# A change to a kernel

A Trainium2 kernel in raw Bass. Each change is traced through the code before it is run; then its result is given, and at the end why.

## The inputs

From the reference program:

~~~python
D_MODEL = 1024
BATCH = 1
SEQ = 512
DEPTH = 2
DEC_BATCH = 8
DEC_SEQ = 1
PAST_LEN = 4096
PAGE_SIZE = 128
N_AB = (DEPTH + 1) // 2
N_C = DEPTH // 2
EPS = 1e-6
D_A = D_MODEL // 2
CONV_W = 31
H_B = 4
D_BV = D_MODEL // 2
D_BK = D_BV // 2
DK_B = D_BK // H_B
DV_B = D_BV // H_B
GATE_RANK = 16
GATE_TAU = 16.0
GLA_CHUNK = 64
D_IN_AB = 2 * D_A + 2 * D_BK + 2 * D_BV + GATE_RANK
H_C = 16
D_NOPE = 64
D_ROPE = 32
D_V = 64
R_Q = 384
R_KV = 256
D_IN_C = R_Q + R_KV + D_ROPE
ROPE_BASE = 10000.0
MLA_SCALE = (D_NOPE + D_ROPE) ** -0.5
Q_BLOCK = 128
H_P = 8
N_KEYS = 128
N_EXPERTS = N_KEYS * N_KEYS
D_KEY = 256
D_HALF = D_KEY // 2
TOPK = 16
PEER_BLOCK = 128
kernel_name = 'hybrid_conv_gla_mla_peer_step'
~~~

The reference program's inputs, by name, type and shape:

~~~text
x_prompt: float32 [1, 512, 1024]
x_sample: float32 [8, 1, 1024]
cache_ckv: float32 [1, 320, 128, 256]
cache_kpe: float32 [1, 320, 128, 32]
state_conv: float32 [1, 8, 30, 512]
state_gla: float32 [1, 8, 4, 64, 128]
page_table: int32 [8, 32]
ab_norm: float32 [1, 1024]
ab_w_in: float32 [1, 1024, 2576]
conv_w: float32 [1, 31, 512]
conv_b: float32 [1, 512]
conv_ln_g: float32 [1, 512]
conv_ln_b: float32 [1, 512]
gla_w_gate: float32 [1, 16, 256]
gla_b_gate: float32 [1, 256]
gla_head_g: float32 [1, 128]
ab_w_out: float32 [1, 1024, 1024]
c_norm: float32 [1, 1024]
c_w_in: float32 [1, 1024, 672]
c_q_norm: float32 [1, 384]
c_kv_norm: float32 [1, 256]
c_w_q_b: float32 [1, 384, 1536]
c_w_uk: float32 [1, 256, 16, 64]
c_w_uv: float32 [1, 256, 16, 64]
c_w_out: float32 [1, 1024, 1024]
ffn_norm: float32 [2, 1024]
peer_w_q: float32 [2, 1024, 2048]
peer_keys: float32 [2, 8, 2, 128, 128]
peer_u: float32 [2, 16384, 1024]
peer_v: float32 [2, 16384, 1024]
final_norm: float32 [1024]
~~~

## The kernel

This version passes the check below. Parts that the changes do not touch are left out, as marked.

~~~python
from contextlib import ExitStack
import itertools
import numpy as np
import concourse.bass as bass
from concourse import mybir
F32 = mybir.dt.float32
I32 = mybir.dt.int32
U32 = mybir.dt.uint32
ALU = mybir.AluOpType
ACT = mybir.ActivationFunctionType
AX = mybir.AxisListType
D_MODEL, SEQ, DEC_BATCH, PAST_LEN, PAGE = 1024, 512, 8, 4096, 128
# ... lines 13 to 28 left out
NP = PAST_LEN // PAGE
# ... lines 30 to 35 left out
def signals(nc, ctx, prefix):
    made = []
    def done():
        nc.clear_and_free_semaphores(made)
        nc.all_engine_barrier()
    def sem(name):
        made.append(nc.alloc_semaphore(prefix + name))
        return made[-1]
    ctx.callback(done)
    return sem
# ... lines 46 to 48 left out
def even_layer(nc, w, out, ident, x_sb):
    with ExitStack() as ctx:
        def sb(name, shape, dt=F32):
            return ctx.enter_context(nc.sbuf_tensor("a_" + name, shape, dt))
        sem = signals(nc, ctx, "a_")
# ... lines 54 to 82 left out
        eps = sb("eps", [128, 1])
# ... lines 84 to 139 left out
        ident_in, norm_in, small_in, state_in = sem("ident_in"), sem("norm_in"), sem("small_in"), sem("state_in")
        gates_in, qk_in, glu_in, vr_in, masks_in, w_out_in = (sem(n) for n in ("gates_in", "qk_in", "glu_in", "vr_in", "masks_in", "w_out_in"))
        tail_out, gla_out = sem("tail_out"), sem("gla_out")
        eps_set, consts, attn_zero, r_gained, ubuf_ready, ubuf_mul = (sem(n) for n in ("eps_set", "consts", "attn_zero", "r_gained", "ubuf_ready", "ubuf_mul"))
        ms_act, ms_dve, root_ready, inv_ready, xs_act, xs_dve, xT_ps, xT_ready = (sem(n) for n in (
# ... lines 145 to 154 left out
        conv_ready, conv_smp, mean_ps, xc_ready, sq_ready, var_ps, lnroot_ready, ln_ready, conv_out = (sem(n) for n in (
            "conv_ready", "conv_smp", "mean_ps", "xc_ready", "sq_ready", "var_ps", "lnroot_ready", "ln_ready", "conv_out"))
        tail_ps, tail_ready, y_ps, y_used, ys_ps, ys_ready = (sem(n) for n in ("tail_ps", "tail_ready", "y_ps", "y_used", "ys_ps", "ys_ready"))
        N_SMALL = 6
        block = ctx.enter_context(nc.Block())
        @block.sync
        def _(sp):
# ... lines 162 to 190 left out
        def _(pool):
# ... lines 192 to 228 left out
        def _(act):
# ... lines 230 to 359 left out
        def _(dve):
# ... lines 361 to 444 left out
            done = {}
# ... lines 446 to 563 left out
        def _(pe):
# ... lines 565 to 724 left out
            def sample_turned():
                pe.wait_ge(smp_b, 1)
                nc.tensor.transpose(ps[3][:, 512:640], b_smp[:], ident[:]).then_inc(bT_ps, 1)
# ... lines 728 to 735 left out
            def variance(b):
                pe.wait_ge(sq_ready, b + 1)
# ... lines 738 to 754 left out
            def out_conv(t):
# ... lines 756 to 759 left out
                last.then_inc(y_ps, 1)
            def out_sample():
                pe.wait_ge(y_used, 1)
# ... lines 763 to 830 left out
RING = 8
# ... lines 832 to 834 left out
NW = NT * H_P
AHEAD = 2
PAIR = 2 * H_P
HEADS_IN = 2
NQ_HEADS = 2 * H_P
END_ORDER = (0, 1, 2, 3, NT)
PAIR_NORM = PAIR - AHEAD - 1
def peer_layer(nc, w, layer, ident, x_sb, smp, shared, out):
    last_layer = layer == 1
    SMP_AT = NW if last_layer else H_P
    SMP_ROUTE = NW - 1 if last_layer else H_P - AHEAD
    SMP_X, SMP_HEADS = NW - 4, NW - 3
    ROUND_AT = PAIR - AHEAD
    NM = NW if last_layer else NW + AHEAD
    NEXT_X = NW - 5
    BEFORE = (TOPK * NW + H_P) * layer
    SMP_ROUTE_NO = SMP_AT
    SMP_SLOT = TOPK * SMP_AT
    ENDS = (0, NT, 1, 2, 3) if layer == 0 else (0, 1, 2, 3, NT)
    END_SLOTS = tuple(itertools.accumulate(H_P if t == NT else TOPK * H_P for t in ENDS))
    with ExitStack() as ctx:
        def sb(name, shape, dt=F32):
# ... lines 857 to 863 stand in the diff
        gain = sb("gain", [128, D_MODEL])
        eps = sb("eps", [128, 1])
        iota16 = sb("iota16", [128, TOPK])
        spread = sb("spread", [DEC_BATCH, 128])
# ... lines 868 to 896 left out
        ids = sb("ids", [128, AHEAD + 1, TOPK], U32)
        gates = sb("gates", [128, AHEAD + 1, TOPK])
# ... lines 899 to 908 left out
        acc = psum("acc", [128, D_MODEL])
        q_banks = psum("q_banks", [128, 2, 512])
        turn = psum("turn", [128, 512])
# ... lines 912 to 918 stand in the diff
        rt, early, looked, routed, routed_early, rel_ready, ex_ready, ex_inverse, gates_ready, smp_step = (sem(n) for n in (
            "rt", "early", "looked", "routed", "routed_early", "rel_ready", "ex_ready", "ex_inverse", "gates_ready", "smp_step"))
        rows_in = shared.rows_in
        dotted, gelud, gated_ready, diag_ready, rows_used, acc_used = (sem(n) for n in ("dotted", "gelud", "gated_ready", "diag_ready", "rows_used", "acc_used"))
        end_set, end_in, end_sq, end_root, end_inv, y_ready, y_out = (sem(n) for n in ("end_set", "end_in", "end_sq", "end_root", "end_inv", "y_ready", "y_out"))
        R_STEPS = 18
        SMP_SUM_AT = 8 if last_layer else 5
# ... lines 926 to 948 stand in the diff
            return m + (m >= SMP_AT)
        def head_of(m):
            return H_P * (m // PAIR) + m % PAIR if m % PAIR < H_P else None
# ... lines 952 to 956 left out
        def with_sample(i):
            return layer == 0 and i < H_P
# ... lines 959 to 961 left out
        def buffer_of(t):
            return x_n[:, (t + NT * layer) % 3, :]
        def kept(m):
            return (m + NW * layer) % (AHEAD + 1)
        def hooked(n, g):
            return n >= ROUND_AT if layer == 0 else n < SMP_X
        @block.sync
        def _(sp):
            steps = itertools.chain(att["sync"](sp), smp_att["sync"](sp))
            def load_head(i):
                of = 1 if i >= NQ_HEADS else layer
                sp.dma_start(w_q[:, i % HEADS_IN], w["w_q_heads"][of, :, i % H_P]).then_inc(w_q_in[i % HEADS_IN], 16)
                sp.dma_start(keys[:, i % HEADS_IN].rearrange("p c n -> p (c n)"), w["keysT"][of][:, D_KEY * (i % H_P):D_KEY * (i % H_P) + D_KEY]).then_inc(w_q_in[i % HEADS_IN], 16)
            if layer == 0:
                sp.dma_start(gain[:], w["ffn_norm"][layer:layer + 1, :].to_broadcast([128, D_MODEL])).then_inc(gain_in, 16)
                load_head(0)
                sp.dma_start(iota16[:], w["iota16"]).then_inc(small_in, 16)
                load_head(1)
                sp.dma_start(spread[:], w["spread8"]).then_inc(small_in, 16)
                sp.dma_start(own_row[:], w["own_row"]).then_inc(small_in, 16)
                sp.dma_start(low_half[:], w["low_half"]).then_inc(small_in, 16)
# ... lines 983 to 992 stand in the diff
                        load_head(i + HEADS_IN)
                    if layer == 0 and n == PAIR and g == 0:
                        sp.wait_ge(xn_ready, NT)
                        sp.dma_start(gain[:], w["ffn_norm"][1:2, :].to_broadcast([128, D_MODEL])).then_inc(gain_in, 16)
                    if last_layer and n == SMP_X - 1 and g == 4:
                        sp.wait_ge(s_ps, score_no(NW - 1) + 1)
                        load_head(NQ_HEADS)
                        load_head(NQ_HEADS + 1)
                    if last_layer and n == SMP_X and g == 1:
                        sp.wait_ge(smp_att["done"], 1)
                        for h in range(HEADS_IN, H_P - 1):
                            w_dst, k_dst = smp_head(h)[0:2]
                            sp.dma_start(w_dst, w["w_q_heads"][layer, :, h]).then_inc(smp_w_in, 16)
                            sp.dma_start(k_dst.rearrange("p c n -> p (c n)"), w["keysT"][layer][:, D_KEY * h:D_KEY * h + D_KEY]).then_inc(smp_w_in, 16)
                    if last_layer and n == SMP_HEADS and g == 2:
                        sp.wait_ge(smp_s_ps, 1)
                        sp.dma_start(w_q[:, 0], w["w_q_heads"][layer, :, H_P - 1]).then_inc(w_q_in[0], 16)
                        sp.dma_start(keys[:, 0].rearrange("p c n -> p (c n)"), w["keysT"][layer][:, D_KEY * (H_P - 1):D_KEY * H_P]).then_inc(w_q_in[0], 16)
                    if n >= 0 and hooked(n, g):
                        next(steps, None)
            for _ in steps:
                pass
            if last_layer:
# ... lines 1016 to 1019 left out
                for e, t in enumerate(END_ORDER):
                    sp.wait_ge(y_ready, e + 1)
                    dst = out["y_prompt"][0, 128 * t:128 * t + 128, :] if t < NT else out["y_sample"][:, 0, :]
                    sp.dma_start(dst, x_sb[0:rows_of(t), t, :]).then_inc(y_out, 16)
                sp.wait_ge(y_out, 16 * len(END_ORDER))
        @block.gpsimd
        def _(pool):
            nc.gpsimd.memset(eps[:], EPS).then_inc(zeroed, 1)
            nc.gpsimd.memset(qT_smp[:], 0.0).then_inc(zeroed, 1)
            nc.gpsimd.memset(rstd[:], 1.0).then_inc(zeroed, 1)
            nc.gpsimd.memset(end_rstd[:], 1.0).then_inc(end_set, 1)
            if layer == 0:
                nc.gpsimd.memset(smp["cqT"][:], 0.0).then_inc(zeroed, 1)
                nc.gpsimd.memset(smp["self_m"][:], NEG_MASK).then_inc(zeroed, 1)
            else:
                nc.gpsimd.memset(xT[:, :, 256:288], 0.0).then_inc(zeroed, 1)
            def gather(slot, at, of=layer):
                if slot >= RING:
                    pool.wait_ge(rows_used, slot - RING + 1)
                nc.gpsimd.indirect_dma_start(out=rows[:, slot % RING, :], out_offset=None, in_=w[f"peer_uv{of}"],
                                             in_offset=bass.IndirectOffsetOnAxis(ap=at, axis=0)).then_inc(rows_in[slot % RING], 16)
# ... lines 1041 to 1061 left out
            if layer == 0:
                pool.wait_ge(routed, route_no(NW) + 1)
# ... lines 1064 to 1066 left out
        def _(act):
            steps = itertools.chain(att["scalar"](act), smp_att["scalar"](act))
            def square(t):
                n = rows_of(t)
                act.wait_ge(zeroed, 3)
                dst = buffer_of(t) if t < NT else x_smp[0:n, :]
                nc.scalar.activation(dst, x_sb[0:n, t, :], ACT.Square, scale=D_MODEL ** -0.5, accum_out=rstd[0:n, t:t + 1]).then_inc(sq_ready, 1)
            def roots(cols, squares):
                act.wait_ge(sq_ready, squares)
                nc.scalar.activation(rstd[:, cols], rstd[:, cols], ACT.Sqrt, bias=eps[:]).then_inc(root_ready, 1)
            def xT_out(t):
                for r in range(2):
                    act.wait_ge(xT_ps, 2 * t + r + 1)
                    if t >= 2:
                        act.wait_ge(q_ps, query_part(H_P * (t // 2) - 1) + 1)
                    nc.scalar.copy(xT[:, 4 * r:4 * r + 4, 128 * (t % 2):128 * (t % 2) + 128], turn[:, :].rearrange("p (k n) -> p k n", k=4)).then_inc(xT_ready, 1)
            def smp_xT_out():
                act.wait_ge(smp_xT_ps, 1)
                nc.scalar.copy(xT[:, :, 256:256 + DEC_BATCH], turn[:, 0:KC * DEC_BATCH].rearrange("p (k n) -> p k n", k=KC)).then_inc(smp_xT, 1)
            def smp_spread_out(b):
                act.wait_ge(smp_spread, b + 1)
                nc.scalar.copy(x_smp[:, 512 * b:512 * b + 512], turn[:, :]).then_inc(smp_full, 1)
            def q_out(i, part):
# ... lines 1090 to 1098 left out
                if twins:
                    u, j = divmod(i % H_P, 4)
                    if i % H_P == 0:
                        act.wait_ge(zeroed, 3)
# ... lines 1103 to 1124 left out
            def smp_q_turned(h):
                act.wait_ge(smp_qT_ps, h + 1)
                u, j = divmod(h, 4)
                if h == 0:
                    act.wait_ge(zeroed, 3)
# ... lines 1130 to 1266 left out
        def _(dve):
# ... lines 1268 to 1397 left out
            def add_to_x(done):
                t = ENDS[done]
                dve.wait_ge(rows_used, END_SLOTS[done])
                if t == NT:
# ... lines 1402 to 1404 left out
                    last.then_inc(acc_used, 1)
# ... lines 1406 to 1410 left out
                last.then_inc(acc_used, 1)
# ... lines 1412 to 1421 left out
            if layer == 0:
# ... lines 1423 to 1428 left out
                dve.wait_ge(small_in, 96)
# ... lines 1430 to 1440 left out
            for n in range(NW):
# ... lines 1442 to 1445 left out
                if n % H_P == 0 and n:
                    dve.wait_ge(xn_ready, t + 1)
                for g in range(GROUPS):
# ... lines 1449 to 1455 left out
                    if layer == 0 and n == NEXT_X and g == 2:
                        inverse(3, slice(0, 2))
                        dve.wait_ge(gain_in, 32)
                        for t in range(2):
                            nc.vector.scalar_tensor_tensor(out=buffer_of(NT + t), in0=x_sb[:, t, :], scalar=rstd[:, t:t + 1], in1=gain[:], op0=ALU.mult, op1=ALU.mult).then_inc(xn_ready, 1)
# ... lines 1461 to 1503 left out
        def _(pe):
            steps = itertools.chain(att["tensor"](pe), smp_att["tensor"](pe))
            def transpose_x(t):
                pe.wait_ge(xn_ready, t + 1)
                for r in range(2):
                    if t or r:
                        pe.wait_ge(xT_ready, 2 * t + r)
                    if t == 2 and r == 0 and layer == 0:
                        pe.wait_ge(smp_full, 2)
                    for k in range(4):
                        at = 512 * r + 128 * k
                        last = nc.tensor.transpose(turn[:, 128 * k:128 * k + 128], buffer_of(t)[:, at:at + 128], ident[:])
                    last.then_inc(xT_ps, 1)
            def smp_transpose_x():
                pe.wait_ge(smp_x, 1)
                pe.wait_ge(xT_ready, 4 * layer + 4)
                for k in range(KC):
                    last = nc.tensor.transpose(turn[:, DEC_BATCH * k:DEC_BATCH * k + DEC_BATCH], x_smp[0:DEC_BATCH, 128 * k:128 * k + 128], ident[0:DEC_BATCH, 0:DEC_BATCH])
                last.then_inc(smp_xT_ps, 1)
            def smp_spread_x(b):
                pe.wait_ge(small_in, 96)
# ... lines 1525 to 1527 left out
                nc.tensor.matmul(turn[:, :], spread[:], x_smp[0:DEC_BATCH, 512 * b:512 * b + 512], start=True, stop=True).then_inc(smp_spread, 1)
            def queries(i, part):
                p, h = divmod(i, H_P)
                no = i + 2 * (part == "late") if i < 2 else query_part(i)
# ... lines 1532 to 1538 stand in the diff
                for c in range(2):
                    for k in range(KC):
                        last = nc.tensor.matmul(q_banks[:, c, lo:hi], w_q[:, i % HEADS_IN, k, 128 * c:128 * c + 128], xT[:, k, lo:hi], start=(k == 0), stop=(k == KC - 1))
                last.then_inc(q_ps, 1)
            def scores(m):
# ... lines 1544 to 1548 left out
                for c in range(2):
                    last = nc.tensor.matmul(s_bank[:, c], qT[:, c, 128 * late:128 * late + 128], keys[:, i % HEADS_IN, c, :], start=True, stop=True)
                last.then_inc(s_ps, 1)
            def smp_queries(h):
                w_of, _, ready, count = smp_head(h)
# ... lines 1554 to 1556 left out
                else:
                    pe.wait_ge(smp_xT, 1)
                    pe.wait_ge(zeroed, 4)
                    pe.wait_ge(s_ready, score_no(NW - 1) + 1)
# ... lines 1561 to 1564 left out
            def smp_turn_queries(h):
# ... lines 1566 to 1568 left out
                else:
                    pe.wait_ge(small_in, 96)
# ... lines 1571 to 1583 left out
            def experts(slot, done, first, end):
                if first and done:
                    pe.wait_ge(acc_used, done)
# ... lines 1587 to 1617 left out
            for n in range(NW):
# ... lines 1619 to 1624 left out
                for g in range(GROUPS):
# ... lines 1626 to 1639 left out
                    if last_layer and n == SMP_X and g == 4:
                        smp_transpose_x()
                    h = 4 * (n - SMP_HEADS) + g // 2
                    if last_layer and 0 <= h < H_P and g % 2 == 0:
                        smp_queries(h)
                    if last_layer and 0 <= h < H_P and g % 2 == 1:
                        smp_turn_queries(h)
                    if last_layer and 0 < h <= H_P and g % 2 == 0:
                        smp_scores(NQ_HEADS + h - 1)
# ... lines 1649 to 1654 left out
            if SMP_AT == NW:
                sample_slots()
            for _ in steps:
                pass
PAST_PIECE, PAST_PIECES = 8, NP // 8
ROW = PAST_PIECE * (R_KV + D_ROPE)
class Shared:
# ... lines 1662 to 1668 stand in the diff
        return self.made[name]
def sample_buffers(nc, ctx):
    def sb(name, shape, dt=F32):
        return ctx.enter_context(nc.sbuf_tensor("smp_" + name, shape, dt))
    return {"row_ids": sb("row_ids", [128, DEC_BATCH * PAST_PIECES], I32),
# ... lines 1674 to 1680 stand in the diff
    ORDER = OLD + NEW
    NB = T0 + 2
    NK = 128 * NB
    PER_TILE, PER_HEAD = 8, 3
    FIRST = 1 + PER_TILE * len(ORDER)
    LEAD = 6
    HEADS_END = FIRST + LEAD + PER_HEAD * H_C
# ... lines 1688 to 1694 stand in the diff
    ck_at, k_at, tq_at, mask_at, end_at = itertools.accumulate((cq_at + 3 * 256, 2 * NK, 2 * NK, 2 * 256, NK))
    arena = sb("arena", [128, end_at])
    w_in = arena[:, 0:N_IN].rearrange("p (k n) -> p k n", k=KC)
    xs = arena[:, N_IN:N_IN + D_MODEL]
# ... lines 1699 to 1711 left out
    W_SLOTS = 4
    assert qx_at + W_SLOTS * KC * 256 <= mask_at
    assert arena_end <= Z_AT
# ... lines 1715 to 1732 left out
    w_in_in, small_in, old_in, xs_sq, root_ready, inv_ready, xs_ready, xT_ps, xT_ready, z_ps = (sem(n) for n in (
# ... lines 1734 to 1736 left out
    wqx_in, wuk_in, wuv_in, wout_in = sem("wqx_in"), sem("wuk_in"), sem("wuv_in"), [sem(f"wout_in{i}") for i in range(W_SLOTS)]
    v_ps, v_ready, k_ps, k_even, k_odd, q_ps, q_ready = (sem(n) for n in ("v_ps", "v_ready", "k_ps", "k_even", "k_odd", "q_ps", "q_ready"))
    s_ps, max_ready, e_ready, sum_inv, p_ready, pT_ps, pT_ready, pv_ps, o_used, y_ps, y_used = (sem(n) for n in (
# ... lines 1740 to 1769 left out
    def sync_steps(sp):
        sp.dma_start(w_in, w["c_w_in"][0].rearrange("(k p) n -> p k n", p=128)).then_inc(w_in_in, 16)
        sp.dma_start(kv_gain[:], w["c_kv_norm"].to_broadcast([128, R_KV])).then_inc(small_in, 16)
        for dst, name in ((sin2, "sin2"), (cos2, "cos2")):
            for j, t in enumerate(NEW):
                sp.dma_start(dst[:, j], w[name][:, t]).then_inc(small_in, 16)
        for dst, name in ((qn_col, "q_norm_cols"), (norm_col, "c_norm_cols")):
            sp.dma_start(dst[:], w[name]).then_inc(small_in, 16)
        sp.dma_start(mask, w["causal"][:, SEQ - NK:SEQ]).then_inc(small_in, 16)
        sp.dma_start(turn_q, w["turn_q"][:, :, 256 * rnd:256 * rnd + 256]).then_inc(small_in, 16)
# ... lines 1780 to 1796 left out
        def load_qx(a):
# ... lines 1798 to 1800 left out
            sp.dma_start(w_qx, w["w_qx"].rearrange("(k p) n -> p k n", p=128)[:, :, 256 * a:256 * a + 256]).then_inc(wqx_in, 16)
# ... lines 1802 to 1811 left out
        def load_out(q):
# ... lines 1813 to 1816 left out
            sp.dma_start(w_out[:, W_SLOTS - 1 - q], w["c_w_out"][0].rearrange("(k p) n -> p k n", p=128)[:, :, 256 * q:256 * q + 256]).then_inc(wout_in[q], 16)
# ... lines 1818 to 1839 left out
    def scalar_steps(act):
        def mean_square(t):
            n, j = rows_of(t), new_no(t)
            act.wait_ge(zeroed, 1)
            if rnd == 0:
                act.wait_ge(acc_used, {0: 1, NT: 2, 1: 3}[t])
            if j:
                act.wait_ge(xT_ps, 2 * j)
            nc.scalar.activation(xs[0:n, :], x_sb[0:n, t, :], ACT.Square, scale=D_MODEL ** -0.5, accum_out=rstd[0:n, j:j + 1]).then_inc(xs_sq, 1)
# ... lines 1849 to 1907 left out
    def vector_steps(dve):
# ... lines 1909 to 1913 left out
            nc.vector.tensor_scalar(smp["row_ids"][:], banks[0][:, 0:32], 128.0 / PAST_PIECE, part[:], ALU.mult, ALU.add).then_inc(ids_ready, 1)
# ... lines 1915 to 1965 left out
        def masked_max(h):
            for i in range(2):
                keys = keys_of(i)
# ... lines 1969 to 1982 left out
        def add_out(q, i):
            dve.wait_ge(y_ps, 2 * q + i + 1)
            at = slice(256 * q, 256 * q + 256)
            nc.vector.tensor_tensor(x_sb[:, T0 + i, at], x_sb[:, T0 + i, at], banks[2 * (q % 2) + i][:, 0:256], ALU.add).then_inc(y_used, 1)
# ... lines 1987 to 2013 left out
    def tensor_steps(pe):
# ... lines 2015 to 2017 left out
        def turn_rows(t):
# ... lines 2019 to 2026 left out
            for r in range(2):
# ... lines 2028 to 2030 left out
                last.then_inc(xT_ps, 1)
        def project(t, first, end):
            n, j = rows_of(t), new_no(t)
            if first == 0:
                pe.wait_ge(xT_ready, 2 * j + 2)
# ... lines 2036 to 2043 left out
        def turn_latents(t):
# ... lines 2045 to 2055 left out
            nc.tensor.transpose(banks[1][:, 256:256 + n], kz[0:n].rearrange("p r d -> p (r d)"), ident[0:n, 0:n]).then_inc(latT_ps, 1)
        def values(a):
            pe.wait_ge(wuv_in, 16 * (a + 1))
            if a:
                pe.wait_ge(q_ready, a)
            else:
                pe.wait_ge(ckvT_ready, len(ORDER))
                pe.wait_ge(cqT_ready, len(NEW))
            for b in range(NB):
                for c in range(2):
                    last = nc.tensor.matmul(banks[2][:, 128 * b:128 * b + 128], ckvT[:, c, key_cols(b)], w_uv[:, c, :], start=(c == 0), stop=(c == 1))
            last.then_inc(v_ps, 1)
        def keys(a):
# ... lines 2069 to 2073 left out
        def queries(a):
            pe.wait_ge(wqx_in, 16 * (a + 1))
# ... lines 2076 to 2103 left out
        def project_out(q, i):
            pe.wait_ge(wout_in[q], 16)
            pe.wait_ge(o_used, H_C // 2)
            if q >= 2:
                pe.wait_ge(y_used, 2 * (q - 2) + i + 1)
            for k in range(KC):
                last = nc.tensor.matmul(banks[2 * (q % 2) + i][:, 0:256], oT[:, k, 128 * i:128 * i + 128], w_out[:, W_SLOTS - 1 - q, k, :], start=(k == 0), stop=(k == KC - 1))
            last.then_inc(y_ps, 1)
        for s in range(STAGES):
# ... lines 2113 to 2129 left out
            if (a := pair_at(s, 5)) is not None:
                values(a)
            if (a := pair_at(s, 4)) is not None:
                keys(a)
            if (a := pair_at(s, 2)) is not None:
                queries(a)
            if (h := head_at(s, 2)) is not None:
                turn_weights(h)
            if (qi := out_at(s, 0)) is not None:
                project_out(*qi)
# ... lines 2140 to 2157 stand in the diff
    past = arena[:, pg_at:pgT_at].rearrange("p (s r) -> p s r", s=PAGES)
    pagesT = arena[:, pgT_at:kpe_at].rearrange("p (c s n) -> p c s n", c=2, s=SLOTS)
    kpeT = arena[:, kpe_at:sc_at].rearrange("p (g n) -> p g n", g=2)
    sc = arena[:, sc_at:pT_at]
# ... lines 2162 to 2174 left out
    qlT, qp128, self_m, olT = smp["qlT"], smp["qp128"], smp["self_m"], smp["olT"]
# ... lines 2176 to 2181 left out
    alpha = sb("alpha", [128, 2])
    sums = sb("sums", [128, 2])
    total = sb("total", [128, 2])
# ... lines 2185 to 2199 stand in the diff
        "s_ps", "top_step", "e_ready", "pT_ps", "pT_ready", "o_ps", "l_step", "o_used"))
    topT_ps, mx_ready, nmx_ready, bias_ps, bias_out, share_ready, lw_ready, total_ps, inv_step, on_ready, fold_ps, olT_ready = (sem(n) for n in (
        "topT_ps", "mx_ready", "nmx_ready", "bias_ps", "bias_out", "share_ready", "lw_ready", "total_ps", "inv_step", "on_ready", "fold_ps", "olT_ready"))
    s_cols, o_cols = banks[2][:, 0:256], banks[2][:, 256:256 + R_KV]
# ... lines 2204 to 2209 left out
    def merge_stage(i, step):
        last = PAST_PIECES * i + PAST_PIECES - 1
        return SETUP + 4 * last + 7 + step * (4 if last + 1 < NPC else 1)
    def merge_at(s, step):
        for i in range(len(ROUND_SEQS)):
# ... lines 2215 to 2217 left out
    def turned_before(i, step):
        return min(PAST_PIECES * i + PAST_PIECES + 1 + step, NPC)
    def old_top(p):
        i = p // PAST_PIECES
# ... lines 2222 to 2224 left out
    def sync_steps(sp):
        def first_sum(i):
# ... lines 2227 to 2230 left out
            sp.dma_start(o_acc[:, i % 2, :], out["new_ckv_sample"][0, ROUND_SEQS[i], :, :].to_broadcast([128, R_KV])).then_inc(o_in[i % 2], 16)
        sp.dma_start(four[:], w["four"]).then_inc(consts_in, 16)
        sp.dma_start(fold[:], w["fold"]).then_inc(consts_in, 16)
        sp.dma_start(fold_h[:], w["fold_h"]).then_inc(consts_in, 16)
        for s in range(STAGES):
            if s == 0:
                sp.wait_ge(free, 8)
                if rnd == 0:
                    sp.dma_start(w_qx, w["w_qx"].rearrange("(k p) n -> p k n", p=128)).then_inc(wqx_in, 16)
                    sp.dma_start(w_ukT, w["w_ukT"]).then_inc(uk_in, 16)
            for i in range(len(ROUND_SEQS)):
                if s == SETUP + 16 * i - 4:
                    first_sum(i)
            if rnd == 1 and s == LAST_AT + 4:
                sp.wait_ge(s_ps, NPC)
                sp.dma_start(w_uv, w["c_w_uv"][0].rearrange("(k p) h n -> p k (h n)", p=128)).then_inc(uv_in, 16)
            if rnd == 1 and s == LAST_AT + 7:
                sp.wait_ge(o_ps, NPC)
                sp.dma_start(w_outs[0], w["c_w_out"][0].rearrange("(k p) n -> p k n", p=128)[:, 0:4, :]).then_inc(wout_in[0], 16)
            if rnd == 1 and s == OUT_AT:
                sp.wait_ge(oT_ps, 1)
                sp.dma_start(w_outs[1], w["c_w_out"][0].rearrange("(k p) n -> p k n", p=128)[:, 4:8, :]).then_inc(wout_in[1], 16)
            yield
    def pool_steps(pool):
        def gather_past(p):
            piece = PAST_PIECES * ROUND_SEQS[p // PAST_PIECES] + p % PAST_PIECES
# ... lines 2257 to 2263 stand in the diff
                pool.wait_ge(stored, att["stores"])
                if rnd == 0:
                    pool.wait_ge(ql_ps, 1)
                else:
                    pool.wait_ge(free, 8)
                for p in range(PAGES):
                    gather_past(p)
            p = piece_at(s, -2)
            if p is not None and p >= PAGES:
                gather_past(p)
            yield
    def scalar_steps(act):
# ... lines 2276 to 2285 left out
        def latent_queries_out():
            act.wait_ge(ql_ps, 1)
            for twin in range(2):
                for odd in range(2):
                    nc.scalar.copy(qlT[:, :, :, H_C * twin:H_C * twin + H_C].rearrange("p c b (a o) -> p o c a b", o=2)[:, odd],
                                   banks[odd][:, 0:128].rearrange("p (c a b) -> p c a b", c=2, a=8)).then_inc(ql_ready, 1)
# ... lines 2292 to 2312 left out
        def shares(i):
# ... lines 2314 to 2318 left out
            nc.scalar.activation(share[:, 1:2], new_top(PAST_PIECES * i + PAST_PIECES - 1), ACT.Exp, bias=share[:, 0:1], scale=MLA_SCALE).then_inc(share_ready, 1)
        yield
        for s in range(STAGES):
# ... lines 2322 to 2340 left out
            if rnd == 1 and s == OUT_AT:
                act.wait_ge(oT_ps, 1)
                nc.scalar.copy(oT, banks[0][:, 0:KC * B].rearrange("p (k b) -> p k b", b=B)).then_inc(oT_ready, 1)
            yield
    def vector_steps(dve):
# ... lines 2346 to 2353 left out
        def rope_queries_out():
            dve.wait_ge(qp_ps, 1)
            src = banks[1][:, :].rearrange("p (h n) -> p n h", h=H_C)[:, 0:B]
            nc.vector.tensor_copy(qp128[:], src).then_inc(qp_ready, 1)
            for twin in range(2):
                nc.vector.tensor_copy(qp_self[:, :, H_C * twin:H_C * twin + H_C], src[0:32]).then_inc(qp_ready, 1)
# ... lines 2360 to 2367 left out
        def rope_query(i):
            dve.wait_ge(consts_in, 48)
            if i:
                dve.wait_ge(s_ps, PAST_PIECES * i)
            nc.vector.tensor_tensor(qpb[:], bc(qp128[:, ROUND_SEQS[i]].unsqueeze(1).unsqueeze(2), [128, 4, 2, H_C]), bc(four[:].unsqueeze(2).unsqueeze(3), [128, 4, 2, H_C]), ALU.mult).then_inc(qpb_ready, 1)
# ... lines 2373 to 2403 left out
        def weighed_sum(i):
# ... lines 2405 to 2407 left out
            dve.wait_ge(l_step, PAST_PIECES * i + PAST_PIECES)
            nc.vector.tensor_tensor(share[:, 2:3], share[:, 1:2], total[:, i % 2:i % 2 + 1], ALU.mult).then_inc(lw_ready, 1)
        def normed(i):
# ... lines 2411 to 2415 left out
            dve.wait_ge(o_used, PAST_PIECES * i + PAST_PIECES)
# ... lines 2417 to 2419 left out
        def folded(i):
            dve.wait_ge(fold_ps, i + 1)
            nc.vector.tensor_copy(olT[:, :, :, ROUND_SEQS[i]], fold_out.rearrange("p (c h) -> p c h", c=2)).then_inc(olT_ready, 1)
        def add_out():
            dve.wait_ge(y_ps, 1)
# ... lines 2425 to 2427 left out
            last.then_inc(y_used, 1)
# ... lines 2429 to 2455 left out
    def tensor_steps(pe):
        def queries():
            pe.wait_ge(wqx_in, 16)
# ... lines 2459 to 2466 left out
        def turn_queries():
# ... lines 2468 to 2474 left out
            last.then_inc(qp_ps, 1)
        def latent_queries():
            pe.wait_ge(uk_in, 16)
            pe.wait_ge(qnT_ready, 2)
            pe.wait_ge(qp_ready, 3)
# ... lines 2480 to 2484 left out
            last.then_inc(ql_ps, 1)
        def self_scores():
            pe.wait_ge(ql_ready, 4)
            for b in range(B):
                dst = banks[2][0:M, b:b + 1]
                for c in range(2):
                    nc.tensor.matmul(dst, qlT[:, c, b, :], smp["ckvT"][:, c, b:b + 1], start=(c == 0), stop=False)
                last = nc.tensor.matmul(dst, qp_self[:, b, :], smp["kpeT"][:, b:b + 1], start=False, stop=True)
            last.then_inc(self_ps, 1)
        def turn_page(bank, p, slot, done):
            for c in range(2):
                for u in range(2):
                    at = R_KV * (slot + u) + 128 * c
                    last = nc.tensor.transpose(bank[:, 256 * c + 128 * u:256 * c + 128 * u + 128], past[:, p % PAGES, at:at + 128], ident[:])
# ... lines 2499 to 2505 stand in the diff
                pe.wait_ge(left_out, 3 * p + r)
            turn_page(banks[0], p, 4 * r, left_ps)
            if r == 1:
# ... lines 2509 to 2511 left out
            if r == 0 and p > PAST_PIECES:
                i, step = divmod(p - PAST_PIECES - 1, PAST_PIECES)
# ... lines 2514 to 2522 left out
        def turn_rope(p):
            pe.wait_ge(left_out, 3 * p + 2)
            for g in range(2):
                at = SLOTS * R_KV + 128 * g
                last = nc.tensor.transpose(banks[0][:, 128 * g:128 * g + 128], past[:, p % PAGES, at:at + 128], ident[:])
            last.then_inc(left_ps, 1)
        def scores(p):
# ... lines 2530 to 2532 left out
            pe.wait_ge(qpb_ready, p // PAST_PIECES + 1)
# ... lines 2534 to 2558 left out
        def turn_top(i):
            pe.wait_ge(top_step, 3 * (PAST_PIECES * i + PAST_PIECES))
            pe.wait_ge(right_act, turned_before(i, 0))
            nc.tensor.transpose(top_row, new_top(PAST_PIECES * i + PAST_PIECES - 1), ident[:]).then_inc(topT_ps, 1)
        def spread_top(i):
            pe.wait_ge(consts, 1)
# ... lines 2565 to 2567 left out
        def total_sums(i):
            pe.wait_ge(lw_ready, i + 1)
            pe.wait_ge(bias_out, i + 1)
            pe.wait_ge(consts_in, 48)
# ... lines 2572 to 2579 left out
        def values():
            pe.wait_ge(olT_ready, len(ROUND_SEQS))
            pe.wait_ge(uv_in, 16)
            for h in range(H_C):
                rows = slice(64 * (h % 2), 64 * (h % 2) + 64)
                for c in range(2):
                    last = nc.tensor.matmul(banks[0][rows, 8 * (h // 2):8 * (h // 2) + 8], w_uv[:, c, 64 * h:64 * h + 64], olT[:, c, h, :], start=(c == 0), stop=(c == 1))
            last.then_inc(oT_ps, 1)
        def project_out(a):
            if a == 0:
                pe.wait_ge(oT_ready, 1)
            pe.wait_ge(wout_in[a], 16)
# ... lines 2592 to 2594 left out
            if a == 1:
                last.then_inc(y_ps, 1)
# ... lines 2597 to 2695 left out
def program(nc, w, out):
    with ExitStack() as ctx:
        ident = ctx.enter_context(nc.sbuf_tensor("ident", [128, 128], F32))
        x_sb = ctx.enter_context(nc.sbuf_tensor("x_sb", [128, NT + 1, D_MODEL], F32))
        even_layer(nc, w, out, ident, x_sb)
        smp = sample_buffers(nc, ctx)
        shared = Shared(nc, ctx)
# ... lines 2703 to 2723 left out
~~~

## The check

Each version is built for the chip and then run in the instruction-level simulator with its race detector on. The run must end, and the outputs must be finite and agree with the reference within bounds. A version can fail by a data race, a semaphore race, a deadlock, NaN or inf, wrong values, a read of memory that it has not written, or a refusal by the build. The simulator fills memory that was never written with NaN and refuses most reads of bytes that still belong to an earlier tile.

## Change 1, to the kernel above

~~~diff
--- before.py
+++ after.py
@@ -857,7 +857,7 @@
             return shared(name, shape, dt)
         def psum(name, shape):
             return ctx.enter_context(nc.psum_tensor(f"p{layer}_{name}", shape, F32))
-        sem = signals(nc, ctx, f"p{layer}_")
+        sem = shared.signals("p_")
         rows = sb("rows", [128, RING, 2 * D_MODEL])
         w_q = sb("w_q", [128, HEADS_IN, KC, D_KEY])
         keys = sb("keys", [128, HEADS_IN, 2, N_KEYS])
@@ -912,7 +912,7 @@
         q_smp = qT[:, 0, :]
         q_cols, s_bank, smp_bank = q_banks[:, :, 0:256 + DEC_BATCH], q_banks[:, :, 512 - N_KEYS:512], turn[:, :].rearrange("p (u c n) -> p u c n", u=2, c=2)
         gain_in, small_in, zeroed = sem("gain_in"), sem("small_in"), sem("zeroed")
-        w_q_in = [sem(f"w_q_in{i}") for i in range(HEADS_IN)]
+        w_q_in = shared.w_q_in
         sq_ready, root_ready, inv_ready, xn_ready, xT_ps, xT_ready = (sem(n) for n in ("sq_ready", "root_ready", "inv_ready", "xn_ready", "xT_ps", "xT_ready"))
         smp_x, smp_xT_ps, smp_xT, smp_spread, smp_full = (sem(n) for n in ("smp_x", "smp_xT_ps", "smp_xT", "smp_spread", "smp_full"))
         q_ps, qT_ready, s_ps, s_ready, smp_s_ps, smp_half, smp_s, smp_w_in, smp_q_ps, smp_q_out, smp_qT_ps, smp_qT = (sem(n) for n in ("q_ps", "qT_ready", "s_ps", "s_ready", "smp_s_ps", "smp_half", "smp_s", "smp_w_in", "smp_q_ps", "smp_q_out", "smp_qT_ps", "smp_qT"))
@@ -926,23 +926,24 @@
         SMP_HALF_AT = (SMP_ROUTE, 0) if last_layer else (SMP_ROUTE - 1, 4)
         SPREAD_PE = ((SMP_ROUTE, 0), (SMP_ROUTE, 1)) if last_layer else ((SMP_ROUTE - 1, 5), (SMP_ROUTE - 1, 6))
         SPREAD_AT = ((SMP_ROUTE, 1), (SMP_ROUTE, 2)) if last_layer else ((SMP_ROUTE - 1, 6), (SMP_ROUTE - 1, 7))
-        att = latent_round(nc, ctx, w, out, ident, x_sb, smp, layer, turn, eps, zeroed, acc_used)
-        smp_att = sample_round(nc, ctx, w, out, ident, x_sb, smp, layer, att)
+        att = latent_round(nc, ctx, shared.signals, w, out, ident, x_sb, smp, layer, turn, eps, zeroed, acc_used)
+        smp_att = sample_round(nc, ctx, shared, w, out, ident, x_sb, smp, layer, att)
         assert att["stages"] <= GROUPS * (NW - ROUND_AT if layer == 0 else PAIR_NORM)
         assert att["stages"] + smp_att["stages"] < (GROUPS * (NW - ROUND_AT) + 5 if layer == 0 else GROUPS * SMP_X)
         if last_layer:
-            for i, (done, times) in enumerate(((small_in, 96), (w_q_in[0], 32), (w_q_in[1], 32), (sq_ready, 2), (root_ready, 2), (inv_ready, 2), (xn_ready, 2), (xT_ps, 4), (xT_ready, 4),
+            shared.start_again()
+            for i, (done, times) in enumerate(((small_in, 96), (sq_ready, 2), (root_ready, 2), (inv_ready, 2), (xn_ready, 2), (xT_ps, 4), (xT_ready, 4),
                                 (q_ps, 4), (qT_ready, 4), (s_ps, 4), (s_ready, 4), (rt, 2 * R_STEPS), (looked, 8), (routed, 2), (rel_ready, 2), (ex_ready, 2), (ex_inverse, 2), (gates_ready, 2))):
                 nc.gpsimd.memset(cand2[:, i % TOPK, i // TOPK:i // TOPK + 1], 0.0).then_inc(done, times)
-            nc.all_engine_barrier()
-        block = ctx.enter_context(nc.Block())
+            nc.all_engine_barrier(sem_only=True)
+        block = ctx.enter_context(nc.Block(no_gpsimd_drain=not last_layer))
         def smp_head(h):
             if HEADS_IN <= h < H_P - 1:
                 at = (h - HEADS_IN) * (KC + 1) * D_KEY
                 return (att["arena"][:, at:at + KC * D_KEY].rearrange("p (k n) -> p k n", k=KC),
                         att["arena"][:, at + KC * D_KEY:at + KC * D_KEY + D_KEY].rearrange("p (c n) -> p c n", c=2), smp_w_in, 32 * (H_P - 1 - HEADS_IN))
             i = NQ_HEADS + (h if h < HEADS_IN else HEADS_IN)
-            return w_q[:, i % HEADS_IN], keys[:, i % HEADS_IN], w_q_in[i % HEADS_IN], 32 * (i // HEADS_IN + 1)
+            return w_q[:, i % HEADS_IN], keys[:, i % HEADS_IN], w_q_in[i % HEADS_IN], 32 * ((NQ_HEADS * layer + i) // HEADS_IN + 1)
         def first_slot(n):
             return TOPK * n + (H_P if n >= SMP_AT else 0)
         def route_no(m):
@@ -983,10 +984,10 @@
                 sp.dma_start(unit64[:], w["unit64"]).then_inc(small_in, 16)
                 sp.dma_start(own_row32[:], w["own_row32"]).then_inc(small_in, 16)
             next(steps, None)
-            for n in range(-AHEAD, NW):
+            for n in range(0 if last_layer else -AHEAD, NW):
                 i = head_of(n + AHEAD)
                 for g in range(GROUPS):
-                    if g == 4 and i is not None and i + HEADS_IN < NQ_HEADS + HEADS_IN * (layer == 0) and n + AHEAD < NW:
+                    if g == 4 and i is not None and i + HEADS_IN < NQ_HEADS + 2 * HEADS_IN * (layer == 0) and n + AHEAD < NM:
                         sp.wait_ge(s_ps, score_no(n + AHEAD + H_P) + 1)
                         if with_sample(i):
                             sp.wait_ge(smp_s_ps, i % H_P + 1)
@@ -1532,7 +1533,7 @@
                 pe.wait_ge(xT_ready, 4 * p + (2 if part == "first" else 4))
                 if part != "first" and with_sample(i):
                     pe.wait_ge(smp_xT, 1)
-                pe.wait_ge(w_q_in[i % HEADS_IN], 32 * (i // HEADS_IN + 1))
+                pe.wait_ge(w_q_in[i % HEADS_IN], 32 * ((NQ_HEADS * layer + i) // HEADS_IN + 1))
                 if no:
                     pe.wait_ge(s_ready, no if no <= 4 else 2 * i)
                 lo, hi = columns(i, part)
@@ -1662,7 +1663,20 @@
     def __init__(self, nc, ctx):
         sem = signals(nc, ctx, "p_")
         self.rows_in = [sem(f"rows_in{i}") for i in range(RING)]
-        self.nc, self.ctx, self.made = nc, ctx, {}
+        self.w_q_in = [sem(f"w_q_in{i}") for i in range(HEADS_IN)]
+        self.past_in = [sem(f"past_in{i}") for i in range(3)]
+        self.nc, self.ctx, self.made, self.sems = nc, ctx, {}, {}
+        self.new_sem = signals(nc, ctx, "")
+    def signals(self, prefix):
+        def sem(name):
+            if prefix + name not in self.sems:
+                self.sems[prefix + name] = self.new_sem(prefix + name)
+            return self.sems[prefix + name]
+        return sem
+    def start_again(self):
+        numbers = sorted(s.num for s in self.sems.values())
+        assert numbers == list(range(numbers[0], numbers[-1] + 1))
+        self.nc.gpsimd.sem_clear(range(numbers[0], numbers[-1] + 1))
     def __call__(self, name, shape, dt):
         if name not in self.made:
             self.made[name] = self.ctx.enter_context(self.nc.sbuf_tensor("p_" + name, shape, dt))
@@ -1674,7 +1688,7 @@
             "ckvT": sb("ckvT", [128, 2, DEC_BATCH]), "kpeT": sb("kpeT", [32, DEC_BATCH]), "cqT": sb("cqT", [128, 3, 32]),
             "qlT": sb("qlT", [128, 2, DEC_BATCH, 2 * H_C]), "qp128": sb("qp128", [128, DEC_BATCH, H_C]), "self_m": sb("self_m", [128, DEC_BATCH]),
             "olT": sb("olT", [128, 2, H_C, DEC_BATCH])}
-def latent_round(nc, ctx, w, out, ident, x_sb, smp, rnd, turn, eps, zeroed, acc_used):
+def latent_round(nc, ctx, signals, w, out, ident, x_sb, smp, rnd, turn, eps, zeroed, acc_used):
     T0 = 2 * rnd
     OLD = tuple(range(T0))
     NEW = (0, NT, 1) if rnd == 0 else (2, 3)
@@ -1688,7 +1702,7 @@
     STAGES = HEADS_END + 4 + 11
     def sb(name, shape, dt=F32):
         return ctx.enter_context(nc.sbuf_tensor(f"r{rnd}_{name}", shape, dt))
-    sem = signals(nc, ctx, f"r{rnd}_")
+    sem = signals("r_")
     N_IN = KC * D_IN_C
     Z_AT = N_IN + 2 * D_MODEL
     cq_at = Z_AT + R_Q + R_KV + 4 * D_ROPE
@@ -2140,18 +2154,19 @@
             yield
     return {"arena": arena, "banks": banks, "stored": stored, "stores": 32 * len(NEW), "stages": STAGES, "cos": cos2[:, 1], "sin": sin2[:, 1],
             "sync": sync_steps, "scalar": scalar_steps, "vector": vector_steps, "tensor": tensor_steps, "done": y_used}
-def sample_round(nc, ctx, w, out, ident, x_sb, smp, rnd, att):
+def sample_round(nc, ctx, shared, w, out, ident, x_sb, smp, rnd, att):
     B, SLOTS, PAGES = DEC_BATCH, PAST_PIECE, 3
     M = 2 * H_C
     ROUND_SEQS = ((0, 1), (2, 3, 4, 5, 6, 7))[rnd]
     SETUP = 12 if rnd == 0 else 7
     NPC = PAST_PIECES * len(ROUND_SEQS)
+    PIECES_BEFORE = PAST_PIECES * (DEC_BATCH - len(ROUND_SEQS)) * rnd
     LAST_AT = SETUP + 4 * (NPC - 1)
     OUT_AT = LAST_AT + 12
     STAGES = LAST_AT + 12 if rnd == 0 else OUT_AT + 7
     def sb(name, shape, dt=F32):
         return ctx.enter_context(nc.sbuf_tensor(f"s{rnd}_{name}", shape, dt))
-    sem = signals(nc, ctx, f"s{rnd}_")
+    sem = shared.signals("s_")
     arena, banks, free, stored = att["arena"], att["banks"], att["done"], att["stored"]
     pg_at, pgT_at, kpe_at, sc_at, pT_at, acc_at, on_at, arena_end = itertools.accumulate((0, PAGES * ROW, 2 * SLOTS * 128, 256, 256, 256, 2 * R_KV, R_KV))
     assert arena_end <= arena.shape[1]
@@ -2185,15 +2200,15 @@
     mx = sb("mx", [1, M])
     nmx = sb("nmx", [1, 4, M])
     share = sb("share", [128, 4])
-    consts_in, consts, past_in = sem("consts_in"), sem("consts"), [sem(f"past_in{i}") for i in range(PAGES)]
+    consts_in, consts, past_in = sem("consts_in"), sem("consts"), shared.past_in
     o_in = [sem(f"o_in{i}") for i in range(2)]
     if rnd == 0:
         wqx_in, uk_in = sem("wqx_in"), sem("uk_in")
         qs_ps, qn_out, qp_step, qnT_ps, qnT_ready, qp_ps, qp_ready, ql_ps, ql_ready, self_ps, self_ready = (sem(n) for n in (
             "qs_ps", "qn_out", "qp_step", "qnT_ps", "qnT_ready", "qp_ps", "qp_ready", "ql_ps", "ql_ready", "self_ps", "self_ready"))
     else:
-        uv_in, wout_in = sem("uv_in"), [sem(f"wout_in{a}") for a in range(2)]
-        oT_ps, oT_ready, y_ps, y_used = sem("oT_ps"), sem("oT_ready"), sem("y_ps"), sem("y_used")
+        uv_in, wout_in = sem("uk_in"), [sem("wqx_in"), sem("wout_in1")]
+        oT_ps, oT_ready, y_ps, y_used = (sem(n) for n in ("ql_ps", "ql_ready", "qp_ps", "qp_ready"))
     left_ps, left_out, right_ps, right_act, right_dve, qpb_ready = (sem(n) for n in (
         "left_ps", "left_out", "right_ps", "right_act", "right_dve", "qpb_ready"))
     s_ps, top_step, e_ready, pT_ps, pT_ready, o_ps, l_step, o_used = (sem(n) for n in (
@@ -2257,7 +2272,7 @@
             if p >= PAGES:
                 pool.wait_ge(o_ps, p - PAGES + 1)
             nc.gpsimd.indirect_dma_start(out=past[:, p % PAGES, :], out_offset=None, in_=w["cache_rows"],
-                                         in_offset=bass.IndirectOffsetOnAxis(ap=smp["row_ids"][:, piece:piece + 1], axis=0)).then_inc(past_in[p % PAGES], 16)
+                                         in_offset=bass.IndirectOffsetOnAxis(ap=smp["row_ids"][:, piece:piece + 1], axis=0)).then_inc(past_in[(PIECES_BEFORE + p) % PAGES], 16)
         nc.gpsimd.memset(one[:], 1.0).then_inc(consts, 1)
         for s in range(STAGES):
             if s == SETUP - (2 if rnd == 0 else 3):
@@ -2499,7 +2514,7 @@
             last.then_inc(done, 1)
         def turn_pages(p, r):
             if r == 0:
-                pe.wait_ge(past_in[p % PAGES], 16 * (p // PAGES + 1))
+                pe.wait_ge(past_in[(PIECES_BEFORE + p) % PAGES], 16 * ((PIECES_BEFORE + p) // PAGES + 1))
                 if p == 0:
                     pe.wait_ge(free, 8)
             if p or r:
~~~

### Trace

1. Hunks in order.
   - The peer semaphores now come from `shared.signals("p_")`, one semaphore per name for both layers.
   - `w_q_in` becomes a `Shared` list that `start_again()` does not clear.
   - `latent_round` and `sample_round` receive the shared source.
   - `start_again()` clears the named range on gpsimd. Two `w_q_in` presets leave the memset list, the barrier becomes `sem_only=True`, and layer 0's block gets `no_gpsimd_drain=True`.
   - The `w_q_in` counts gain `NQ_HEADS * layer`.
   - The SP loop of layer 1 starts at 0, and layer 0 also loads heads 18 and 19.
   - `past_in` is shared and offset by `PIECES_BEFORE`.
   - Round 1 reuses the names `uk_in`, `wqx_in`, `ql_ps`, `ql_ready`, `qp_ps`, `qp_ready`.

2. Head loads in layer 0. NW = 32, AHEAD = 2, PAIR = 16. At n = -2 the SP has i = 0 and loads head 2. At n = 20 and 21, i = 14 and 15 load 16 and 17. At n = 30, `head_of(32)` = 16, 18 < 20 and 32 < NM = 34, so `load_head(18)` is issued; n = 31 loads 19. `of = 1` and `i % H_P` give layer 1's heads 2 and 3. At n = 22, m = 24 gives None. Slot 0 thus receives 10 loads, value 320, and slot 1 the same.

3. Head loads in layer 1. At n = 0, i = 2 loads head 4, so heads 2 and 3 are neither skipped nor doubled. The wait for head 2 is 32*((16+2)//2+1) = 320, which matches. Head 14 waits 32*16 = 512, the 16th load. `load_head(16)` is load 17 and `smp_head(0)` waits 32*17 = 544. Head 7 of the sample uses i = 18 and waits 576, met by the last two DMAs into slot 0. Slot 1 for i = 17 waits 544, also right.

4. Can loads 18 and 19 overwrite weights still needed? They wait for `s_ps` at `score_no(40) + 1` and `score_no(41) + 1`. The unchanged presets `(q_ps, 4)` and `(s_ps, 4)` say that both parts of layer 1's heads 0 and 1 are scored in layer 0. `score_no` is left out; the replaced code used it for these heads in layer 1. `with_sample(16)` is false, so no sample wait is added.

5. Does the SP's new wait at n = 30, g = 4 starve PE? Hooks start at n = 14, so this point is hook 132. Round 0 of the latent part has FIRST = 25, HEADS_END = 79, STAGES = 94. The sample round has LAST_AT = 40, STAGES = 52. Its SP work sits at stages 0, 8 and 24, all near or below hook 94 + 24 = 118. Nothing remains in layer 0 for PE to need from SP after hook 132. No cycle.

6. Loads 18 and 19 may be in flight when layer 0's block ends. `w_q` and `keys` go through `shared(name, ...)`, so their bytes persist. `w_q_in` was created outside `self.sems`, so the clear cannot touch it. The same holds for `rows_in`, whose prefetch gathers also cross the boundary.

7. Contiguity. `rows_in`, `w_q_in` and `past_in` are allocated before `new_sem` is used. Layer 0 allocates all its names before its `nc.Block()`, and layer 1 adds `wout_in1` before `start_again`. Nothing printed is allocated between them and kept. The assert also guards against clearing a foreign number. The allocator itself is not shown.

8. Clear against late increments. The earlier version cleared the layer's semaphores straight after the block exit, and the new clear stands at the same point up to allocation. DMA-driven ones, `small_in`, `gain_in` (32) and `consts_in` (48), have waits for the full count. Without the gpsimd drain, Pool's own increments matter: `consts` is waited by `spread_top`, and the `zeroed` memsets are at the head of the block. `end_set` of layer 0 is an early memset followed by two more, at the start of a strict-FIFO queue, and many waits such as `routed` follow. It is complete long before the exit.

9. After the clear, gpsimd adds the presets and then joins the barrier, so no other engine waits on an old value. A `sem_only` barrier does not promise that the preset memsets have finished, but a wait on a preset semaphore can only be met by the memset's own increment. Starting from zero, an early arrival merely blocks.

10. Are the 18 memsets into `cand2` ordered with DVE's writes there? They touch (i % 16, i // 16), all distinct. DVE's routing of m = 2 waits on `rt` and needs new scores, which need `q_ps`, `s_ready` and `xT_ready` presets. Memsets 12 to 17 come after `rt`. Only `looked` through `gates_ready` cover them, and layer 1's first expert slots use `gates` already. The exact DVE order is left out. This is the riskiest spot for a race.

11. Past pieces. PAST_PIECES = 4; round 0 has 8 pieces, so semaphores 0, 1, 2 receive 3, 3, 2 increments of 16. Round 1 has `PIECES_BEFORE` = 8: p = 0 uses semaphore 2 and waits 16*3 = 48; p = 1 uses 0 and waits 64; p = 23 gives 31, semaphore 1, wait 176, its 11th gather. Buffer indices stay `p % PAGES`. Gathers p and p + 3 share a semaphore but are separated by `o_ps`.

12. Renamed round 1 signals. `uv_in` and `wout_in[0]` wait 16 on semaphores cleared after round 0, and `oT_ps`, `oT_ready`, `y_ps` wait 1. The round 0 users of those names are under `rnd == 0`. Prefixes `p_`, `r_`, `s_` keep names apart within a layer.

13. Layer 0 no longer ends with the extra barrier of `done()`. Freed SBUF is reused only after the block exit, and layer 1's gpsimd barrier follows before its block. Pool's undrained work is gathers whose rows land in the shared `rows`; reads of `ids` are finished once `rows_in` is met, which precedes reuse of that third of the ring.

14. Weighing. Counts, ring offsets and the SP wait all close. The riskiest new access is the undrained preset memset into `cand2`; its cover is the increment on each memset, with DVE's exact waits unseen. No printed line gives a failure, so the forecast is a pass, with a race next.

Verdict before the run: it passes the check (chance of passing: 75 in 100).

### Result

The version passed the check. It also gave the right result on a Trainium2 chip.

## Why change 1 passed

A near version deadlocked:

~~~text
DeadlockException: Deadlock detected!
simulate(): machine quiescent with 54 timeline(s) still parked — deadlock:
  core 0 I-16173: parked on SemWait { wait: SyncWait { sync_type: semaphore, id: 174, ant_name: Some("r_latT_ps"), wait_mode: sem_ge_imm, wait_value: Some(1), wait_reg: None }, receive_overhead_ns: 0 }
  core 0 I-16360: parked on Pool's wait for descriptor-ring space: semaphore 211 is at 0 and must reach 32, the software DGE's count for a DMA issued earlier. If it was cleared without a dma_reset, or decremented other than by inc_swdge_sem(mode="sub"), Pool hangs here on hardware too.
[cut]
~~~

From that version to this one (the hunks that bear on the fault; 3 others are left out):

~~~diff
--- before.py
+++ after.py
@@ -1665,4 +1665,5 @@
         self.rows_in = [sem(f"rows_in{i}") for i in range(RING)]
         self.w_q_in = [sem(f"w_q_in{i}") for i in range(HEADS_IN)]
+        self.past_in = [sem(f"past_in{i}") for i in range(3)]
         self.nc, self.ctx, self.made, self.sems = nc, ctx, {}, {}
         self.new_sem = signals(nc, ctx, "")
@@ -2160,4 +2161,5 @@
     SETUP = 12 if rnd == 0 else 7
     NPC = PAST_PIECES * len(ROUND_SEQS)
+    PIECES_BEFORE = PAST_PIECES * (DEC_BATCH - len(ROUND_SEQS)) * rnd
     LAST_AT = SETUP + 4 * (NPC - 1)
     OUT_AT = LAST_AT + 12
@@ -2199,5 +2201,5 @@
     nmx = sb("nmx", [1, 4, M])
     share = sb("share", [128, 4])
-    consts_in, consts, past_in = sem("consts_in"), sem("consts"), [sem(f"past_in{i}") for i in range(PAGES)]
+    consts_in, consts, past_in = sem("consts_in"), sem("consts"), shared.past_in
     o_in = [sem(f"o_in{i}") for i in range(2)]
     if rnd == 0:
@@ -2271,5 +2273,5 @@
                 pool.wait_ge(o_ps, p - PAGES + 1)
             nc.gpsimd.indirect_dma_start(out=past[:, p % PAGES, :], out_offset=None, in_=w["cache_rows"],
-                                         in_offset=bass.IndirectOffsetOnAxis(ap=smp["row_ids"][:, piece:piece + 1], axis=0)).then_inc(past_in[p % PAGES], 16)
+                                         in_offset=bass.IndirectOffsetOnAxis(ap=smp["row_ids"][:, piece:piece + 1], axis=0)).then_inc(past_in[(PIECES_BEFORE + p) % PAGES], 16)
         nc.gpsimd.memset(one[:], 1.0).then_inc(consts, 1)
         for s in range(STAGES):
@@ -2513,5 +2515,5 @@
         def turn_pages(p, r):
             if r == 0:
-                pe.wait_ge(past_in[p % PAGES], 16 * (p // PAGES + 1))
+                pe.wait_ge(past_in[(PIECES_BEFORE + p) % PAGES], 16 * ((PIECES_BEFORE + p) // PAGES + 1))
                 if p == 0:
                     pe.wait_ge(free, 8)
~~~

Layer 0 and layer 1 now share semaphores by name, and `start_again()` runs `sem_clear` over every one in `self.sems`. The weak point is the semaphores raised by gathers issued from Pool. The message gives the rule: Pool waits for descriptor-ring space by the software DGE's recorded count for an earlier DMA, and if the semaphore, still below that count, was cleared "without a dma_reset", Pool hangs here.

In the near version `past_in` came from `sem(f"past_in{i}")` under the "s_" source, so the clear reached it. Round 0's eight gathers raise the three semaphores to 48, 48 and 32. Semaphore 211, found at 0 and owed 32, is likely one of them; the message does not name it. The `r_latT_ps` wait is likely a consequence.

Here `self.past_in` is made by the separate `signals(nc, ctx, "p_")`, outside `self.sems`, as are `rows_in` and `w_q_in`. The values survive, so round 1 must count on: `PIECES_BEFORE` = 8. Piece 0 raises semaphore 2 and waits for 48, the third gather on it; piece 23 waits for 176 on semaphore 1, the eleventh. The increment and the wait use the same shifted index, while the buffer stays `p % PAGES`.

The HWDGE loads `w_q_in` likewise continue, from 320 per slot.

The trace in hindsight. The forecast was right, but the decisive reason is missing. Steps 6 and 11 come nearest: `rows_in` and `w_q_in` escape the clear, and the `past_in` counts are exact. No step says why a gather's semaphore must not be cleared without a dma_reset.

Step 9 is false in "can only be met by the memset's own increment": `q_ps` and `s_ps`, for instance, are also raised by PE's matmuls. Step 14 is false in "The riskiest new access is the undrained preset memset into `cand2`": the near version hung at Pool's wait for descriptor-ring space.

Step 8 weighs the clear by its place and not by its kind. Steps 4, 10 and 13 lean on left-out lines (`score_no`, DVE's routing), and step 5 on an unprinted `GROUPS`. The pass settles their doubts for this run, including that over the `cand2` presets.

To carry over. When semaphores are reused across phases through a plain `sem_clear`, check that none of them counts DMAs issued from Pool; keep those outside the cleared range and continue their index and count together.
